# A change to a kernel

A Trainium2 kernel in Tile. Each change is traced through the code before it is run; then its result is given, and at the end why.

## The inputs

From the reference program:

~~~python
D_MODEL = 1024
BATCH = 1
SEQ = 256
DEPTH = 2
HY_WIDTH = D_MODEL // 4
HY_GROUPS = 4
ATT_WIDTH = D_MODEL // 2
ATT_HEADS = 4
ATT_HEAD_DIM = ATT_WIDTH // (2 * ATT_HEADS)
POOL_WINDOWS = (2, 4, 8, 16)
POOL_WIDTH = D_MODEL - HY_WIDTH - ATT_WIDTH
POOL_GROUP = POOL_WIDTH // len(POOL_WINDOWS)
IN_WIDTH = 3 * HY_WIDTH + 3 * ATT_WIDTH + POOL_WIDTH
ROPE_THETA = 500000.0
ROPE_DIM = ATT_HEAD_DIM // 4
Q_BLOCK = 128
HY_EMB = 33
HY_BANDS = (HY_EMB - 1) // 2
HY_FILTER_HIDDEN = 64
HY_DECAY_TARGET = 1e-2
HY_FAST_DECAY = 0.3
HY_SLOW_DECAY = 1.5
HY_SHIFT = 0.0
N_GROUPS = 4
EXPERTS_PER_GROUP = 4
N_EXPERTS = N_GROUPS * EXPERTS_PER_GROUP
TOP_K_IN_GROUP = 2
D_EXPERT = 256
PLE_DIM = 256
LN_EPS = 1e-5
RMS_EPS = 1e-5
DN_ALPHA = (2 * DEPTH) ** 0.25
DN_BETA = (8 * DEPTH) ** -0.25
MEM_LEN = 256
N_MIXERS = 2
N_LAYERS_A = (DEPTH + 1) // 2
N_LAYERS_B = DEPTH // 2
MEM_HEADS = 4
MEM_HEAD_DIM = 128
MEM_W = MEM_HEADS * MEM_HEAD_DIM
CHUNK = 128
A_WIDTH = D_MODEL
def setup_inputs(seed=0):
    out = dict(first_inputs(seed))
    for name, value in second_inputs(seed + 1).items():
        if name != "x":
            out[name + "_2"] = value
    return out
def setup_inputs(seed=0):
    import zlib
    import numpy as np
    out = dict(_drawn_inputs(seed))
    spreads = {}
    factors = {'moe_bgf': 3.57,
     'ple_bg': 3.264,
     'mem_norm_g_2': 2.699,
     'mem_qn_g_2': 3.821,
     'mem_kn_g_2': 4.442,
     'b_q_norm_g_2': 5.398,
     'b_qn_g_2': 4.496,
     'b_kn_g_2': 5.039,
     'moe_b_expert_2': 5.022}
    for name, (base, spread) in spreads.items():
        noise = np.random.default_rng([zlib.crc32(name.encode()), seed]).standard_normal(out[name].shape)
        drawn = base * np.exp(spread * noise) if base else spread * noise
        out[name] = jnp.asarray(drawn.astype(out[name].dtype))
    for name, factor in factors.items():
        out[name] = (out[name] * factor).astype(out[name].dtype)
    return out
~~~

## The kernel

This version passes the check below. Parts that the changes do not touch are left out, as marked.

~~~python
import math
from contextlib import ExitStack, nullcontext
import numpy as np
import concourse.bass as bass
import concourse.tile as tile
from concourse import mybir
from concourse.bass import ds
from concourse._compat import with_exitstack
from concourse.masks import make_identity
F32 = mybir.dt.float32
F32R = mybir.dt.float32r
BF16 = mybir.dt.bfloat16
I32 = mybir.dt.int32
AF = mybir.ActivationFunctionType
OP = mybir.AluOpType
AX = mybir.AxisListType.X
# ... lines 17 to 25 left out
NG = 4
# ... lines 27 to 89 left out
def _layout(items, axis):
    off, where = 0, {}
    for n, v in items:
        where[n] = (off, v.shape[axis])
        off += v.shape[axis]
    return where, off
def _consts():
# ... lines 97 to 99 left out
    fw = np.concatenate([np.cos(ang), -np.sin(ang)], axis=1)
    fw[:, 256] = 1.0 - 2.0 * (np.arange(T) % 2)
    iv = np.concatenate([np.cos(ang.T) * 2.0, -np.sin(ang.T) * 2.0], axis=0)
# ... lines 103 to 108 left out
    zz = np.concatenate([t01, np.cos(wpos * bands), -np.sin(wpos * bands)], axis=-1).astype(np.float32)
# ... lines 110 to 121 left out
    rc = np.concatenate([cs, cs], axis=1)
    rs = np.concatenate([-sn, sn], axis=1)
# ... lines 124 to 139 left out
def _stream(inp):
# ... lines 141 to 145 left out
    for i in range(DEPTH):
        w = g["w_in"][i]
        w = np.concatenate([w[:, 0:768], w[:, 2304:2560], w[:, 768:2304]], axis=1)
# ... lines 149 to 159 left out
        for e in range(E1):
            add(f"x1{i}{e}", _tiles(np.concatenate([g["moe_w1"][i, e], g["moe_w3"][i, e]], axis=1), 0, 512, 4))
            add(f"x1{i}{e}d", _tiles(g["moe_w2"][i, e], 0, D, 2))
    for i in range(DEPTH):
# ... lines 164 to 168 left out
        else:
# ... lines 170 to 173 left out
            add("bin2", np.concatenate([w320, np.zeros((2, 128, 2048 - 1280), np.float32)], axis=2))
            w = g["b_w_q_up_2"][0].reshape(512, 8, 192)
            w = np.concatenate([w[:, :, :128].reshape(512, 1024), w[:, :, 128:].reshape(512, 512)], axis=1)
# ... lines 177 to 183 left out
        for e in range(E2):
            add(f"x2{i}{e}", _tiles(np.concatenate([g["moe_w_gate_2"][i, e], g["moe_w_up_2"][i, e]], axis=1), 0, 512, 4))
            add(f"x2{i}{e}d", _tiles(g["moe_w_down_2"][i, e], 0, D, 2))
    where, off = {}, 0
    for n, c in names:
        where[n] = (off, c)
        off += c
    return where, np.concatenate(parts, axis=0)
def pack(inp):
    g = {k: _np(v) for k, v in inp.items()}
    A, L = {}, {}
    A["x"] = g["x"].reshape(T, D)
    A["mem"] = g["mem_2"].reshape(T, D)
    A["pT"] = np.stack([g["p"][i, 0].T.reshape(2, 128, T).transpose(1, 0, 2).reshape(128, 512) for i in range(DEPTH)])
    A["pos"] = g["positions_2"].reshape(2, 128).T
    ri = _row_items(inp)
    L["row"], _ = _layout(ri, 0)
    A["row"] = np.concatenate([v for _, v in ri]).reshape(1, -1)
    c1, c2 = _consts()
    L["c1"], _ = _layout(c1, 1)
    A["c1"] = np.concatenate([v for _, v in c1], axis=1)
    pc = c2 + _vec_items(inp)
    L["pc"], _ = _layout(pc, 1)
    A["pc"] = np.concatenate([v for _, v in pc], axis=1)
    A["r1"] = np.stack([_tiles(np.concatenate([g["moe_wgc"][i], g["moe_wgf"][i]], axis=1), 0, 20, 8)[0] for i in range(DEPTH)])
    A["r2"] = np.stack([_tiles(np.concatenate([g["moe_w_group_2"][i], g["moe_w_expert_2"][i]], axis=1), 0, 36, 8)[0] for i in range(DEPTH)])
    f = np.zeros((128, 128 + 128 + 512), np.float32)
    for i in range(DEPTH):
        r = slice(64 * i, 64 * i + 64)
        f[:33, r] = g["hy_fw1"][i]
        f[r, 128 + 64 * i:192 + 64 * i] = g["hy_fw2"][i]
        f[r, 256:] = g["hy_fw3"][i]
    A["fil"] = f
    pw = np.zeros((DEPTH, 128, 2, 128), np.float32)
    for i in range(DEPTH):
        for q in range(4):
            s = (q % 2) * 64
            pw[i, s:s + 64, q // 2, s:s + 64] = g["pool_w"][i, q]
    A["plw"] = pw.reshape(DEPTH, 128, 256)
    A["ws"] = g["a_w_s_2"][0].transpose(2, 0, 1).reshape(128, 1024)
    L["w"], A["w"] = _stream(inp)
    A = {k: np.ascontiguousarray(v) for k, v in A.items()}
    return A, L
class Parts:
    def __init__(self, k, n, name):
        self.n = n
        if n <= 4:
            t = k.s8([128, 2, 4, 256], name, F32R)
            self.t = [(t[:, 0], t[:, 1])]
            self.per = 4
        else:
            a, b = k.s8([128, 8, 256], name + "h", F32R), k.s8([128, 8, 256], name + "l", F32R)
            self.t = [(a[:, 0:4], b[:, 0:4]), (a[:, 4:8], b[:, 4:8])]
            if n > 8:
                t = k.s8([128, 2, 4, 256], name + "x", F32R)
                self.t.append((t[:, 0], t[:, 1]))
    def hi(self, k, s=slice(None)):
        return self.t[k // 4][0][:, k % 4, s]
    def lo(self, k, s=slice(None)):
        return self.t[k // 4][1][:, k % 4, s]
    def hir(self, k0, k1, s=slice(None)):
        return self.t[k0 // 4][0][:, k0 % 4:(k1 - 1) % 4 + 1, s]
    def lor(self, k0, k1, s=slice(None)):
        return self.t[k0 // 4][1][:, k0 % 4:(k1 - 1) % 4 + 1, s]
def a2(a):
    return a.rearrange("p (a b) -> p a b", a=2)
def a4(a):
    return a.rearrange("p (a b) -> p a b", a=4)
def a8(a):
    return a.rearrange("p (a b) -> p a b", a=8)
def flat(a):
    return a.rearrange("p a b -> p (a b)")
class DiffAttention:
    def __init__(self, k, i, qkT, vv, nlam, lam_init, EX, AT, cat):
        self.k, self.i, self.qkT, self.vv, self.nlam, self.lam_init = k, i, qkT, vv, nlam, lam_init
        self.EX, self.AT, self.cat = EX, AT, cat
        self.sm = [k.sb([128, 2, 4], "asm", bufs=2) for _ in range(2)]
        self.cf = [k.sb([128, 4, 4], "acf", bufs=2) for _ in range(2)]
        self.po = [None, None]
    def scores(self, qt, hp):
        k, nc, v = self.k, self.k.nc, self.k.nc.vector
        qs = slice(qt * 128, (qt + 1) * 128)
# ... lines 266 to 275 stand in the diff
                nc.scalar.activation(ex[:, z, c, :], sc[c][:, z * 256:(z + 1) * 256], AF.Exp, bias=nm[:, c, z:z + 1], accum_out=sm[:, c, h:h + 1])
        hs = slice(2 * hp, 2 * hp + 2)
        v.reciprocal(cf[:, 0, hs], sm[:, 1, hs])
        v.scalar_tensor_tensor(cf[:, 0, hs], cf[:, 0, hs], self.nlam, sm[:, 0, hs], op0=OP.mult, op1=OP.mult)
        for z in range(2):
            h = 2 * hp + z
            v.scalar_tensor_tensor(ex[:, z, 0, :], ex[:, z, 1, :], cf[:, 0, h:h + 1], ex[:, z, 0, :], op0=OP.mult, op1=OP.add)
    def values(self, qt, hp):
        k, nc = self.k, self.k.nc
        ex = self.EX[:, hp]
        aT = self.AT[:, hp].rearrange("p (a b c) -> p a b c", a=2, b=2)
        pt = k.ps()
        for z in range(2):
            for kc in range(2):
                k.transp(pt[:, (z * 2 + kc) * 128:(z * 2 + kc + 1) * 128], ex[:, z, 0, kc * 128:(kc + 1) * 128])
        nc.scalar.activation(aT, pt.rearrange("p (a b c) -> p a b c", a=2, b=2), AF.Copy)
        if hp == 0:
            self.po[qt] = k.ps()
        for z in range(2):
            h = 2 * hp + z
            for kc in range(2):
                k.mm(self.po[qt][:, h * 128:(h + 1) * 128], aT[:, z, kc, :], self.vv[:, kc, h * 128:(h + 1) * 128], h == 0 and kc == 0)
    def norm(self, qt):
        k, nc, v = self.k, self.k.nc, self.k.nc.vector
        qs = slice(qt * 128, (qt + 1) * 128)
        sm, cf, cat = self.sm[qt], self.cf[qt], self.cat
        on = a4(self.AT[:, 2 + qt])
        p4 = a4(self.po[qt])
        nc.scalar.activation(on, p4, AF.Square)
        v.reduce_sum(cf[:, 1, :], on, axis=AX)
        v.reciprocal(cf[:, 2, :], sm[:, 0, :])
        v.tensor_mul(cf[:, 1, :], cf[:, 1, :], cf[:, 2, :])
        v.scalar_tensor_tensor(cf[:, 1, :], cf[:, 1, :], 1.0 / 128.0, cf[:, 2, :], op0=OP.mult, op1=OP.mult)
        v.tensor_scalar(cf[:, 1, :], cf[:, 1, :], LN_EPS, -1.0, op0=OP.add, op1=OP.mult)
        k.rsqrt(cf[:, 3, :], cf[:, 1, :], 4)
        v.scalar_tensor_tensor(cf[:, 3, :], cf[:, 3, :], 1.0 - self.lam_init, cf[:, 2, :], op0=OP.mult, op1=OP.mult)
        v.tensor_mul(on, p4, cf[:, 3, :, None].to_broadcast([128, 4, 128]))
        pt = k.ps()
        for h in range(4):
            k.transp(pt[:, h * 128:(h + 1) * 128], on[:, h, :])
        q = a4(pt)
        g_ = k.vec(f"subg{self.i}")
        for c in (2, 4):
            a = slice(c - 2, c)
            nc.scalar.activation(cat.hir(c, c + 2, qs), q[:, a], AF.Copy, scale=g_)
            v.scalar_tensor_tensor(cat.lor(c, c + 2, qs), q[:, a], g_, cat.hir(c, c + 2, qs).bitcast(F32), op0=OP.mult, op1=OP.subtract)
class HyenaPool:
    def __init__(self, k, i, plw, Y):
        self.k, self.i, self.plw, self.Y = k, i, plw, Y
        HY = k.s8([128, 4, 2, 256], "HY")
        self.uc, self.vx = [HY[:, n] for n in range(3)], HY[:, 3]
        self.pinv, self.PL = k.pinv, k.PL
    def project(self, hT, work):
        k, nc, v, g = self.k, self.k.nc, self.k.nc.vector, self.k.nc.gpsimd
        up, s2, s4 = [self.PL[:, n] for n in range(3)]
        for b in (1, 0):
            pp = k.proj_T(f"win{self.i}{b}", hT, KD, {c: w for (z, c), w in work.items() if z == b})
            for c in range(4):
                q = pp[c // 2][:, (c % 2) * 256:(c % 2 + 1) * 256]
                n = b * 4 + c
                if n < 6:
                    y = self.uc[n // 2][:, n % 2, :]
                    nc.scalar.activation(y, q, AF.Identity, bias=k.vec(f"cb{self.i}", n), scale=k.vec(f"cw{self.i}1", n))
                    v.scalar_tensor_tensor(y[:, 1:], q[:, :255], k.vec(f"cw{self.i}0", n), y[:, 1:], op0=OP.mult, op1=OP.add)
                    v.scalar_tensor_tensor(y[:, :255], q[:, 1:], k.vec(f"cw{self.i}2", n), y[:, :255], op0=OP.mult, op1=OP.add)
                else:
                    nc.scalar.activation(up[:, n - 6, 8:264], q, AF.Copy)
        g.tensor_add(s2[:, :, 1:271], up[:, :, 0:270], up[:, :, 1:271])
        g.tensor_add(s4[:, :, 2:270], s2[:, :, 1:269], s2[:, :, 3:271])
        g.tensor_add(s2[:, 1, 4:268], s4[:, 1, 2:266], s4[:, 1, 6:270])
        g.tensor_add(s4[64:128, 1, 8:264], s2[64:128, 1, 4:260], s2[64:128, 1, 12:268])
        g.tensor_mul(s2[0:64, 0, 8:264], s2[0:64, 0, 8:264], self.pinv[0:64, 0])
        g.tensor_mul(s2[64:128, 0, 8:264], s4[64:128, 0, 8:264], self.pinv[64:128, 0])
        g.tensor_mul(s2[0:64, 1, 8:264], s2[0:64, 1, 8:264], self.pinv[0:64, 1])
        g.tensor_mul(s2[64:128, 1, 8:264], s4[64:128, 1, 8:264], self.pinv[64:128, 1])
        self.pm = s4[:, :, 0:256]
        g.tensor_sub(self.pm, s2[:, :, 8:264], up[:, :, 8:264])
        v.tensor_mul(self.vx, self.uc[2], self.uc[1])
    def transform(self):
        k, nc = self.k, self.k.nc
# ... lines 356 to 360 left out
        nc.scalar.activation(vt, a2(p), AF.Copy)
# ... lines 362 to 367 left out
    def finish(self, filt, cat):
# ... lines 369 to 374 left out
        v.tensor_mul(Y[:, 0:2], a2(pr), F[:, 0])
        v.tensor_mul(tm, a2(pi), F[:, 1])
        v.memset(tm[0:1, 0, :], 0.0)
        v.tensor_sub(Y[:, 0:2], Y[:, 0:2], tm)
        v.tensor_mul(Y[:, 2:4], a2(pr), F[:, 1])
        tm = uc[1]
        v.tensor_mul(tm, a2(pi), F[:, 0])
# ... lines 382 to 392 left out
        k.split(vx, cat.hir(0, 2), cat.lor(0, 2))
        p = k.ps()
        po = up[:, :, 0:256]
        for c in range(2):
            k.mm(p[:, c * 256:(c + 1) * 256], plw[:, c, :], pm[:, c, :], c == 0)
            v.tensor_scalar(po[:, c], p[:, c * 256:(c + 1) * 256], k.vec(f"plb{self.i}", c), k.vec(f"pls{self.i}", c), op0=OP.add, op1=OP.mult)
        k.split(po, cat.hir(6, 8), cat.lor(6, 8))
class Kern:
    def __init__(self, ctx, tc, I, L, out):
        self.tc, self.nc, self.I, self.L, self.out = tc, tc.nc, I, L, out
        mk = lambda name, bufs=1, **k: ctx.enter_context(tc.tile_pool(name=name, bufs=bufs, **k))
# ... lines 404 to 409 left out
        self.after, self.last = None, None
    def const(self, shape, dt=F32, name=None):
        return self.cpool.tile(shape, dt, name=name)
    def sb(self, shape, name, dt=F32, bufs=1):
        return self.spool.tile(shape, dt, name=name, tag=name, bufs=bufs)
    def tmp(self, n):
        return self.spool.tile([128, 384], F32, name="tmp", tag="tmp", bufs=4)[:, :n]
    def s8(self, shape, name, dt=F32):
        return self.bpool.tile(shape, dt, name=name, tag="s8", bufs=NS)
    def pp(self):
        return self.ppool.tile([128, 512], F32, name="pp", tag="pp")
    def ps(self):
        return self.ppool.tile([128, 512], F32, name="pa", tag="pa")
# ... lines 423 to 493 left out
    def mm(self, out, lhsT, rhs, start):
        with self.behind(self.after):
            self.last = self.nc.tensor.matmul(out, lhsT, rhs, start=start, stop=True, skip_group_check=True)
# ... lines 497 to 500 left out
    def split(self, x, hi, lo):
        self.nc.scalar.activation(hi, x, AF.Copy)
        self.nc.vector.tensor_sub(lo, x, hi.bitcast(F32))
    def transp(self, out, x):
        self.nc.tensor.transpose(out, x, self.ident[:x.shape[0], :x.shape[0]])
    def proj(self, name, xT, kn, n=512):
        pp = [self.pp(), self.pp()]
        for k in range(kn):
            wh, wl = self.w_split(name, k // 4, (k % 4) * n, n)
            for t in range(2):
                ts = slice(t * 128, (t + 1) * 128)
                self.mm3(pp[t][:, :n], xT.hi(k, ts), xT.lo(k, ts), wh, wl, k == 0)
        return pp
    def proj_T(self, name, xT, kn, work={}):
        pp = [self.pp(), self.pp()]
        for k in range(kn):
# ... lines 517 to 521 left out
            for c in range(4):
                sl = slice(c * 128, (c + 1) * 128)
# ... lines 524 to 536 left out
    def out_proj(self, name, cat, order, onto=None, hooks={}, tail=4):
        pp = onto or [[self.pp(), self.pp()] for _ in range(2)]
        n_ = len(order)
        def chunk(i, t, w, ns=(0, 1)):
            ts = slice(t * 128, (t + 1) * 128)
            k = order[i]
            for n in ns:
                self.mm3(pp[t][n], cat.hi(k, ts), cat.lo(k, ts), w[n][0], w[n][1], i == 0 and not onto)
# ... lines 545 to 559 left out
    def rsqrt(self, y, x, n, cols=False):
        v = self.nc.vector
        t = self.sb([128, 16], "nwt", bufs=2)[:, :n]
# ... lines 563 to 565 left out
        for c in f:
            if cols:
                for j in range(n):
                    q = slice(j, j + 1)
# ... lines 570 to 575 left out
    def sums(self, t, pieces, st=None, last=False):
        st = self.sb([128, 2, 2, 6], "bst", bufs=2) if st is None else st
# ... lines 578 to 580 left out
    def stats(self, st, m, eps):
        v = self.nc.vector
        mv = self.sb([128, 6, 2], "bmv", bufs=2)
# ... lines 584 to 589 left out
    def rms_row(self, st, m, t, dst, given=None):
        v = self.nc.vector
        mv = self.sb([128, 5], "rmv", bufs=4)
# ... lines 593 to 601 left out
    def to_T(self, src, n, out, gname):
        nc = self.nc
        for k in range(0, n, 2):
# ... lines 605 to 608 left out
            for kk in range(2):
                q = p[:, kk * 256:(kk + 1) * 256]
                g = self.vec(gname, k + kk)
                nc.scalar.activation(out.hi(k + kk), q, AF.Copy, scale=g)
# ... lines 613 to 623 left out
    def head_scale(self, dst, ss, n, dim, mul):
        v = self.nc.vector
        t = self.sb([128, 16], "hsc", bufs=2)[:, :n]
# ... lines 627 to 630 left out
    def setup(self):
        nc, I = self.nc, self.I
# ... lines 633 to 648 left out
        self.identb = self.const([128, 128], BF16, name="identb")
        nc.gpsimd.tensor_copy(self.identb, self.ident)
# ... lines 651 to 666 left out
    def prep_loads(self):
        nc, I = self.nc, self.I
# ... lines 669 to 673 left out
        self.causb = self.const([128, 128], BF16, name="causb")
        nc.gpsimd.tensor_copy(self.causb, self.sm[:, 1664:1792])
        self.pos = self.sb([128, 2], "posi", I32)
        nc.sync.dma_start(self.pos, I["pos"])
    def small_loads(self):
        nc, I = self.nc, self.I
# ... lines 680 to 687 left out
        self.table("win", a2(z2[:, 1024:1536]))
    def lambdas(self):
# ... lines 690 to 695 left out
        for i in range(DEPTH):
            v.reduce_sum(ls[:, i, 0:2], lt[:, i], axis=AX)
        nc.scalar.activation(ls[:, :, 2:4], ls[:, :, 0:2], AF.Exp)
# ... lines 699 to 707 left out
    def ln_hat(self, st, src=None):
        mv = self.stats(st, 2, LN_EPS)
        for t in range(2):
            for n in range(2):
# ... lines 712 to 715 left out
                else:
                    self.nc.scalar.activation(y, x, AF.Identity, bias=mv[:, 4, t:t + 1], scale=mv[:, 3, t:t + 1])
# ... lines 718 to 720 left out
    def ln_gain(self, t, gb, e, s=slice(None)):
# ... lines 722 to 724 left out
    def ln_T(self, gain, shift):
        nc, v = self.nc, self.nc.vector
        hT = Parts(self, KD, "hT")
        for k in range(0, KD, 2):
# ... lines 729 to 732 left out
            for kk in range(2):
                x, q = self.tmp(256), slice(k + kk, k + kk + 1)
                nc.scalar.activation(x, p[:, kk * 256:(kk + 1) * 256], AF.Identity, bias=shift[:, q], scale=gain[:, q])
# ... lines 736 to 738 left out
    def filters(self, i):
# ... lines 740 to 746 left out
        wn, x, h2 = a2(z2[:, 1024:1536]), z2[:, 1536:1792], z2[:, 1792:2048]
        rn = self.sb([128, 4], "frn", bufs=2)
# ... lines 749 to 760 left out
        r = slice(64 * i, 64 * i + 64)
# ... lines 762 to 778 left out
        for s in range(2):
# ... lines 780 to 784 left out
            nc.scalar.activation(FX[:, s], a2(p), AF.Copy)
# ... lines 786 to 791 left out
    def mix1(self, i, hT, gb, work):
# ... lines 793 to 801 left out
        def qkv(b):
            pp = self.proj(f"win{i}{b + 2}", hT, KD)
            for t in range(2):
# ... lines 805 to 818 left out
                nc.scalar.activation(qkT[:, b, :, t * 128:(t + 1) * 128], a4(p), AF.Copy, scale=0.125 if b == 0 else 1.0)
# ... lines 820 to 829 left out
        cat = Parts(self, 8, "cat")
        H.finish(self.filt, cat)
        EX = self.s8([128, 2, 2, 2, 256], "EX")
        AT = self.s8([128, 4, 512], "AT")
        A = DiffAttention(self, i, qkT, vv, nlam, lam_init, EX, AT, cat)
# ... lines 835 to 847 left out
        return cat
    def hyena_tables(self):
        self.FI = self.s8([128, 2, 1024], "FI")
        self.fw, self.iv = a2(self.FI[:, 0]), a4(self.FI[:, 1])
# ... lines 852 to 862 left out
    def router(self, E, ws, rbias, hT, cap):
# ... lines 864 to 870 left out
        nc.scalar.activation(lt, p[:, :256], AF.Identity, bias=self.vec(rbias))
# ... lines 872 to 882 left out
    def route(self, E, cap):
        A = self.sb([128, 64], "rA", BF16)[:, :2 * E]
        G = self.sb([128, 64], "rG")[:, :2 * E]
        return dict(A=a2(A), G=a2(G), E=E, cap=cap, ns=E * cap, D=[], late=[], row=None)
    def choose(self, r, t0, t1, c, X, after=None):
# ... lines 888 to 898 left out
        m, ex = take(nt, 8), take(nt, NG)
# ... lines 900 to 902 left out
        def first_max(dst, src, mx, kv):
            _, a, b = src.shape
            km = take(a, 1)
            v.reduce_max(mx, src, axis=AX)
            v.tensor_tensor(kv, src, bc(mx, b), op=OP.is_equal)
            v.tensor_mul(kv, kv, self.key[:, None, 8 - b:8].to_broadcast([128, a, b]))
            v.reduce_max(km, kv, axis=AX)
# ... lines 910 to 918 left out
        def gates():
            v.tensor_sub(ex, c, bc(m[:, :, 0:1], NG))
            nc.scalar.activation(ex, ex, AF.Exp)
            v.reduce_sum(m[:, :, 1:2], ex, axis=AX)
            v.reciprocal(m[:, :, 1:2], m[:, :, 1:2])
            v.tensor_sub(em[0], em[1], em[0])
            v.tensor_mul(em[0], em[0], gc)
            v.reduce_sum(m[:, :, 4:5], groups(em[0][:, :, 0]), axis=AX)
            nc.scalar.activation(m[:, :, 4:5], m[:, :, 4:5], AF.Exp)
            v.tensor_scalar(m[:, :, 5:6], m[:, :, 4:5], 1.0, None, op0=OP.add)
            v.reciprocal(m[:, :, 5:6], m[:, :, 5:6])
# ... lines 930 to 936 left out
    def places(self, r, t0, t1, pc=None):
# ... lines 938 to 951 left out
        def most():
            mx = self.sb([128, 1], "omx")
            v.reduce_max(mx, pc[:, 2 * E:3 * E], axis=AX)
# ... lines 955 to 957 left out
    def slots(self, r, b, tiles=(0, 1)):
# ... lines 959 to 968 left out
    def overflow(self, r, th, tl, pre, affine, xT, y, pz):
# ... lines 970 to 972 left out
        with self.tc.If(r["over"] > cap, preferred_fallthrough_block=False):
            for k in range(0, KD, 2):
# ... lines 975 to 980 left out
                for kk in range(2):
                    q, gain = p[:, kk * 256:(kk + 1) * 256], self.vec(affine[0], k + kk)
                    if affine[1] is None:
                        nc.scalar.activation(xT[:, k + kk, :], q, AF.Copy, scale=gain)
                    else:
                        nc.scalar.activation(xT[:, k + kk, :], q, AF.Identity, bias=self.vec(affine[1], k + kk), scale=gain)
            go = a2(self.tmp(2 * E))
# ... lines 988 to 990 left out
                v.tensor_mul(go, go, r["row"][:, 0, :, None].to_broadcast([128, 2, E]))
            ctr = self.sb([128, 1], "octr")
            v.memset(ctr, 1.0)
            with self.tc.For_i(0, E, 1) as e:
                oh = a2(self.tmp(2 * E))
# ... lines 996 to 998 left out
                v.reduce_sum(gs, oh, axis=AX)
# ... lines 1000 to 1010 left out
                for t in range(2):
                    a = self.tmp(256)
                    nc.scalar.activation(a, pp[t][:, 0:256], AF.Silu, scale=1.0 if r["row"] is None else r["row"][:, 0, t:t + 1])
# ... lines 1014 to 1025 left out
    def combine_prep(self, r):
# ... lines 1027 to 1029 left out
        row = r["row"]
# ... lines 1031 to 1040 left out
        S = [a[:, z] for a in st for z in range(2)]
# ... lines 1042 to 1057 left out
        v.reduce_sum(gs[:, 0], gm, axis=AX)
        r["S"], r["gate"] = S, gs[:, 0]
        if row is not None:
            v.reduce_sum(gs[:, 1], p[:, :, 2 * ne:w], axis=AX)
            v.tensor_mul(gs[:, 0], gs[:, 0], gs[:, 1])
            r["factor"] = gs[:, 1]
    def gather_mm(self, p, r, th, tl, b, k, tiles=(0, 1)):
# ... lines 1065 to 1069 left out
    def experts(self, r, th, tl, pre, affine, y=None, each=None, later=(0, 1), begun={}):
# ... lines 1071 to 1076 left out
        def gather(b):
# ... lines 1078 to 1080 left out
            for k in range(0, KD, 2):
# ... lines 1082 to 1087 left out
                if shift is None:
                    nc.scalar.activation(xg[:, k, :], p[:, :256], AF.Copy, scale=self.vec(gain, k))
                    v.tensor_scalar(xg[:, k + 1, :], p[:, 256:], self.vec(gain, k + 1), None, op0=OP.mult)
                else:
                    nc.scalar.activation(xg[:, k, :], p[:, :256], AF.Identity, bias=self.vec(shift, k), scale=self.vec(gain, k))
# ... lines 1093 to 1104 left out
        def turn(j):
            pg = pgs.pop(j)
            a = self.tmp(256)
            nc.scalar.activation(a, pg[:, 0:256], AF.Silu, scale=1.0 if r["row"] is None else r["factor"][:, j:j + 1])
# ... lines 1109 to 1112 left out
            aT = a2(self.tmp(256))
            nc.scalar.activation(aT, a2(pt[:, :256]), AF.Copy)
            aTs[j] = aT
        parts = {}
        def down(j, q):
# ... lines 1118 to 1129 left out
            self.split(py[:, :c], yh[:, :c], yl[:, :c])
# ... lines 1131 to 1133 left out
        def combine(j, qs):
            c = width(j)
            for z in range(2):
                for q in qs:
# ... lines 1138 to 1181 left out
    def first(self):
# ... lines 1183 to 1195 left out
        for i in range(DEPTH):
            self.stage(f"1{i}", 0)
            cat = self.mix1(i, hT, gb, {(1, 1): filt, (1, 3): filt, (1, 5): filt, (1, 7): filt, (0, 1): filt} if i == 0 else {})
            gb = self.ln_rows(f"ln1{i}")
            self.stage(f"1{i}", 1)
            po = self.out_proj(f"wout{i}", cat, [0, 1, 6, 7, 2, 3, 4, 5])
# ... lines 1202 to 1205 left out
            for t in range(2):
                for n in range(2):
                    s = slice(n * 512, (n + 1) * 512)
                    v.scalar_tensor_tensor(h[:, t, s], h[:, t, s], ALPHA, po[t][n], op0=OP.mult, op1=OP.add)
# ... lines 1210 to 1218 left out
            for t in range(2):
                for x in range(2):
                    s = slice(x * 512, (x + 1) * 512)
                    self.split(h[:, t, s], th[:, t, s], tl[:, t, s])
# ... lines 1223 to 1256 left out
    def ple_inputs(self, i, PB):
        nc, v = self.nc, self.nc.vector
        pT = a2(PB[:, 2])
        pw = self.s8([128, 2, D], "pw")
        w = self.w_get(f"wp{i}", 0)
        for t in range(2):
            for n in range(2):
# ... lines 1264 to 1266 left out
                nc.scalar.activation(pw[:, t, n * 512:(n + 1) * 512], p, AF.Copy, scale=0.5)
        return pw
    def ple(self, i, hT, PB, pw, gb):
        nc, v, h = self.nc, self.nc.vector, self.h
        for n in range(2):
            pp = self.proj(f"wg{i}{n}", hT, KD)
            s = slice(n * 512, (n + 1) * 512)
            for t in range(2):
                z = PB[:, 3]
                v.tensor_add(z, pp[t], PB[:, n])
                nc.scalar.activation(z, z, AF.Tanh, scale=0.5)
                v.scalar_tensor_tensor(pw[:, t, s], z, 1.0, pw[:, t, s], op0=OP.add, op1=OP.mult)
        def stream():
            for n in range(2):
                s = slice(n * 512, (n + 1) * 512)
# ... lines 1282 to 1285 left out
    def rms(self, src, dst, given=None):
        st = None
        r = self.sb([128, 2], "rmr", bufs=4)
# ... lines 1289 to 1291 left out
        for t in range(2):
            for n, x in enumerate(src[t]):
                if n == 0:
                    self.nc.vector.tensor_scalar(dst[t][n], x, r[:, t:t + 1], None, op0=OP.mult)
                else:
                    self.nc.scalar.activation(dst[t][n], x, AF.Copy, scale=r[:, t:t + 1])
# ... lines 1298 to 1306 left out
    def mem_prep(self, mT):
        nc, v = self.nc, self.nc.vector
        kv = self.s8([128, 2, 1024], "kv")
        self.kmT, self.vm = a4(kv[:, 0]), a2(kv[:, 1])
# ... lines 1311 to 1313 left out
        for t in range(2):
            sq, kx = z[:, t, 0], z[:, t, 1]
            nc.scalar.activation(sq, a4(pk[t]), AF.Square)
            st = self.sb([128, 2, 4], "mst", bufs=2)
            v.reduce_sum(st[:, 0, :], sq, axis=AX)
# ... lines 1319 to 1326 left out
    def mem_queries(self, i, name, hT, row, given=None):
        nc, v = self.nc, self.nc.vector
        qg = self.sb([128, 1], "qg", bufs=2)
# ... lines 1330 to 1335 left out
        for c in range(2):
            nc.scalar.activation(sq[:, 2 * c:2 * c + 2, :], a2(pp[c]), AF.Square)
            nc.scalar.activation(qT[:, 2 * c:2 * c + 2, :], a2(pp[c]), AF.Copy, scale=qg)
# ... lines 1339 to 1342 left out
        rq = self.sb([128, 2, 8], "mrq", bufs=2)
# ... lines 1344 to 1350 left out
    def mem_attention(self, q, cat, c0):
# ... lines 1352 to 1354 left out
        MX = self.s8([128, 4, 2, 256], "MX")
        for hp in range(2):
            pT = MP[:, hp]
            for t in range(2):
                ts = slice(t * 128, (t + 1) * 128)
                p = self.ps()
                for z in range(2):
                    self.mm(p[:, z * 256:(z + 1) * 256], qT[:, 2 * hp + z, ts], self.kmT[:, 2 * hp + z, :], z == 0)
                r = rq[:, t * 4 + 2 * hp:t * 4 + 2 * hp + 2]
                nm = self.sb([128, 3, 2], "mnm", bufs=4)
                v.tensor_reduce(nm[:, 0, :], a2(p), axis=AX, op=OP.max, negate=True)
                v.tensor_mul(nm[:, 0, :], nm[:, 0, :], r)
                ex = MX[:, 2 * hp + t]
                pt = self.ps()
                for z in range(2):
                    nc.scalar.activation(ex[:, z, :], p[:, z * 256:(z + 1) * 256], AF.Exp, bias=nm[:, 0, z:z + 1], scale=r[:, z:z + 1], accum_out=nm[:, 1, z:z + 1])
                v.reciprocal(nm[:, 2, :], nm[:, 1, :])
                for z in range(2):
                    v.tensor_scalar(ex[:, z, :], ex[:, z, :], nm[:, 2, z:z + 1], None, op0=OP.mult)
                    for kc in range(2):
                        self.transp(pt[:, (z * 2 + kc) * 128:(z * 2 + kc + 1) * 128], ex[:, z, kc * 128:(kc + 1) * 128])
                nc.scalar.activation(pT[:, :, :, ts], pt.rearrange("p (a b c) -> p a b c", a=2, b=2), AF.Copy)
            po = self.ps()
            for z in range(2):
                h = 2 * hp + z
                for kc in range(2):
                    self.mm(po[:, z * 256:(z + 1) * 256], self.vm[:, kc, h * 128:(h + 1) * 128], pT[:, z, kc, :], z == 0 and kc == 0)
            k = c0 + 2 * hp
            self.split(a2(po), cat.hir(k, k + 2), cat.lor(k, k + 2))
# ... lines 1384 to 1399 left out
    def gmlp(self, hT, cat, row, given):
# ... lines 1401 to 1404 left out
        for b in range(2):
            pp = self.proj(f"ain{2 + b}", hT, KD)
            for t in range(2):
                nc.scalar.activation(vv[:, t, b * 512:(b + 1) * 512], pp[t], AF.Gelu, scale=row[:, 0, t:t + 1])
# ... lines 1409 to 1421 left out
        for b in range(2):
            pp = self.proj_T(f"ain{b}", hT, KD)
            for c in range(2):
                u = uT[:, 4 * b + 2 * c:4 * b + 2 * c + 2, :]
                v.tensor_mul(u, a2(pp[c]), rb[:, None, :].to_broadcast([128, 2, 256]))
                nc.scalar.activation(u, u, AF.Gelu)
        GM = self.s8([128, 2, 2, 256], "GM")
        for g in range(0, 8, 2):
# ... lines 1430 to 1434 left out
            for z in range(2):
                v.scalar_tensor_tensor(a2(m[:, z, :]), a2(p[:, z * 256:(z + 1) * 256]), self.vec("alng", g + z),
                                       bt[:, g + z, None, :].to_broadcast([128, 2, 128]), op0=OP.mult, op1=OP.add)
            v.tensor_mul(m, m, uT[:, g:g + 2, :])
            self.split(m, cat.hir(g, g + 2), cat.lor(g, g + 2))
        self.mem_attention(q, cat, 8)
# ... lines 1441 to 1471 left out
    def mla(self, hT, cat, row):
        nc, v = self.nc, self.nc.vector
        tq, tk = self.rot
        qg = self.sb([128, 1], "qg", bufs=2)
# ... lines 1476 to 1488 left out
        mq = self.mem_queries(1, "bin0", hT, row)
        ks = self.sb([128, 3, 2, 8], "kss")
        W = self.s8([128, 4, 512], "W")
        sq = a2(self.tmp(128))
        v.tensor_mul(sq, kr, kr)
        krm = self.sb([128, 2, 1], "krm")
        v.reduce_sum(krm, sq, axis=AX)
        krr = self.spool.tile([128, 160], F32, name="krr", tag="rGHL", bufs=1)[:, :128].rearrange("p (a b) -> p a b", a=2)
        self.rotate((krr[:, :, 0:32], krr[:, :, 32:64]), (kr[:, :, 0:32], kr[:, :, 32:64]), [tk[:, :, j, :] for j in range(4)], [128, 2, 32])
        knT = self.s8([128, 8, 256], "knT")
        RT = self.s8([128, 2, 4, 256], "RT")
        qrT, krT = RT[:, 0], RT[:, 1]
        def up2(name, n):
            pz = [self.pp(), self.pp()]
            for k in range(2):
                wh, wl = self.w_split(name, 0, k * 1024 + n * 512, 512)
                for t in range(2):
                    ts = slice(t * 128, (t + 1) * 128)
                    self.mm3(pz[t], kT.hi(k, ts), kT.lo(k, ts), wh, wl, k == 0)
            return pz
        def keys(n):
            pz = up2("kup", n)
            for t in range(2):
                nc.scalar.activation(W[:, 2 * n + t, :], pz[t], AF.Copy)
            for t in range(2):
                for h in range(4):
                    nc.scalar.activation(self.tmp(128), W[:, 2 * n + t, h * 128:(h + 1) * 128], AF.Square, accum_out=ks[:, 0, n, t * 4 + h:t * 4 + h + 1])
            v.tensor_add(a2(ks[:, 1, n]), a2(ks[:, 0, n]), krm.to_broadcast([128, 2, 4]))
            self.head_scale(ks[:, 2, n], ks[:, 1, n], 8, 192.0, 1.0)
            for t in range(2):
                kx = a4(W[:, 2 * n + t])
                v.tensor_mul(kx, kx, ks[:, 2, n, t * 4:t * 4 + 4, None].to_broadcast([128, 4, 128]))
                p = self.ps()
                for h in range(4):
                    self.transp(p[:, h * 128:(h + 1) * 128], kx[:, h, :])
                nc.scalar.activation(knT[:, 4 * n:4 * n + 4, t * 128:(t + 1) * 128], a4(p), AF.Copy)
        qs = self.sb([128, 3, 2, 8], "qss")
        qnT = self.s8([128, 8, 256], "qnT")
        V = self.s8([128, 4, 512], "W")
        def queries(n):
            pp = self.proj_T(f"qup{n}", cT, 4)
            pz = self.ps()
            for c in range(2):
                sq, h = a2(V[:, c]), 4 * n + 2 * c
                nc.scalar.activation(sq, a2(pp[c]), AF.Square)
                if c == 0:
                    nc.scalar.activation(qnT[:, h:h + 2, :], a2(pp[c]), AF.Copy, scale=qg)
                else:
                    v.tensor_scalar(qnT[:, h:h + 2, :], a2(pp[c]), qg, None, op0=OP.mult)
                for t in range(2):
                    for z in range(2):
                        o = t * 4 + 2 * c + z
                        self.mm(pz[:, o:o + 1], sq[:, z, t * 128:(t + 1) * 128], self.ones, o == 0)
            v.tensor_copy(qs[:, 0, :, 4 * n:4 * n + 4], a2(pz[:, 0:8]))
        keys(0)
        queries(0)
        keys(1)
        queries(1)
        pp = self.proj("qup2", cT, 4)
        for t in range(2):
            sq, qx = V[:, t], V[:, 2 + t]
            nc.scalar.activation(sq, pp[t], AF.Square)
            v.reduce_sum(qs[:, 1, t, :], a8(sq), axis=AX)
            x, y = a8(pp[t]), a8(qx)
            self.rotate((y[:, :, 0:32], y[:, :, 32:64]), (x[:, :, 0:32], x[:, :, 32:64]), [tq[:, t, j, :] for j in range(4)], [128, 8, 32])
            p = self.ps()
            for c in range(4):
                self.transp(p[:, c * 128:(c + 1) * 128], qx[:, c * 128:(c + 1) * 128])
            nc.scalar.activation(qrT[:, :, t * 128:(t + 1) * 128], a4(p), AF.Copy)
        v.tensor_add(qs[:, 0], qs[:, 0], qs[:, 1])
        self.head_scale(flat(qs[:, 2]), flat(qs[:, 0]), 16, 192.0, 192.0 ** -0.5)
        for t in range(2):
            kx = a8(V[:, t])
            v.tensor_mul(kx.rearrange("p (n h) d -> p n h d", n=2), krr[:, t, None, None, :].to_broadcast([128, 2, 4, 64]),
                         ks[:, 2, :, t * 4:t * 4 + 4, None].to_broadcast([128, 2, 4, 64]))
            p = self.ps()
            for c in range(4):
                self.transp(p[:, c * 128:(c + 1) * 128], flat(kx[:, 2 * c:2 * c + 2, :]))
            nc.scalar.activation(krT[:, :, t * 128:(t + 1) * 128], a4(p), AF.Copy)
        vv = self.s8([128, 2, D], "vv")
# ... lines 1569 to 1585 stand in the diff
                e = a2(LX[:, hp % 2, t * 256:t * 256 + 2 * w])
                for z in range(2):
                    nc.scalar.activation(e[:, z, :], p[:, z * w:(z + 1) * w], AF.Exp, bias=nm[:, 0, z:z + 1], scale=r[:, z:z + 1], accum_out=nm[:, 1, z:z + 1])
                v.reciprocal(nm[:, 2, :], nm[:, 1, :])
                for z in range(2):
# ... lines 1591 to 1600 stand in the diff
                self.transp(pt[:, 256:384], ex[hp, 1][:, z, 128:256])
                pT = self.tmp(384)
# ... lines 1603 to 1609 stand in the diff
            pz = up2("vup", n)
            for t in range(2):
                nc.scalar.activation(vv[:, t, n * 512:(n + 1) * 512], pz[t], AF.Copy)
        for hp in range(4):
            values(hp)
            if hp < 2:
                scores(hp + 2)
        self.mem_attention(mq, cat, 8)
    def second(self, gb):
        nc, v, g = self.nc, self.nc.vector, self.nc.gpsimd
        gp = self.sb([128, 2, KD], "gp")
        for j, x in enumerate("gb"):
            v.tensor_mul(gp[:, j], self.vecs(f"l2{x}1"), self.vecs("n1g0"))
        y = None
        for i in range(DEPTH):
            row = self.sb([128, 2, 2], "row", bufs=2)
            if i == 0:
                hT = self.ln_T(gp[:, 0], gp[:, 1])
                def given():
                    for t in range(2):
                        for s in (slice(0, 512), slice(512, 1024)):
                            self.ln_gain(t, gb, v, s)
                    self.row_squares(row)
            else:
                for t in range(2):
                    self.keep(y, t)
                hT = Parts(self, KD, "hT")
                self.to_T([self.h[:, 0], self.h[:, 1]], KD, hT, f"n1g{i}")
                for t in range(2):
                    self.row_factors(row, t, self.halves(t))
            W, bias = self.router_loads_2(i)
            self.stage(f"2{i}", 0)
            cat = Parts(self, 12, "cat")
            if i == 0:
                self.gmlp(hT, cat, row, given)
            else:
                self.mla(hT, cat, row)
            self.router_weights_2(i, W)
            self.stage(f"2{i}", 1)
            y = self.residual(g)
            yT = self.s8([128, KD, 256], "yT")
            row = self.sb([128, 2, 2], "row", bufs=2)
            l = a2(self.sb([128, 72], "rl"))
            r = self.route(E2, CAP2)
            r["row"] = row
            def rows(t):
                self.keep(y, t, True)
                return self.row_factors(row, t, y[t])
            def turn(t):
                ts = slice(t * 128, (t + 1) * 128)
                for n in range(2):
                    p = self.ps()
                    for c in range(4):
                        k = 4 * n + c
                        self.transp(p[:, c * 128:(c + 1) * 128], self.h[:, t, k * 128:(k + 1) * 128])
                    if n == 0 and t == 0:
                        v.tensor_copy(yT[:, 4 * n:4 * n + 4, ts], a4(p))
                    else:
                        nc.scalar.activation(yT[:, 4 * n:4 * n + 4, ts], a4(p), AF.Copy)
            def logits(t):
                ts = slice(t * 128, (t + 1) * 128)
                p = self.ps()[:, :NG + E2]
                for k in range(KD):
                    self.mm(p, yT[:, k, ts], W[:, k, :], k == 0)
                v.scalar_tensor_tensor(l[:, t], p, row[:, 0, t:t + 1], bias, op0=OP.mult, op1=OP.add)
            def choice(t, after=None):
                self.choose(r, t, t + 1, l[:, t, :NG], l[:, t, NG:], after)
            parts = []
            def split(t):
                if t == 0:
                    parts.extend([self.s8([128, 2, D], "th", F32R), self.s8([128, 2, D], "tl", F32R)])
                th, tl = parts
                for n in range(2):
                    s = slice(n * 512, (n + 1) * 512)
                    nc.scalar.activation(th[:, t, s], self.h[:, t, s], AF.Copy)
                    g.tensor_sub(tl[:, t, s], self.h[:, t, s], th[:, t, s].bitcast(F32))
            def turned():
                turn(0)
                split(0)
            self.out_proj("aout" if i == 0 else "bout", cat, list(range(12)), y, {0: lambda: rows(0), HK[0]: turned, HK[1]: lambda: logits(0)})
# ... lines 1690 to 1696 left out
            split(1)
# ... lines 1698 to 1710 left out
        for q in range(4):
            s, u = slice(q * 256, (q + 1) * 256), slice(q % 2 * 256, (q % 2 + 1) * 256)
# ... lines 1713 to 1718 left out
    def keep(self, y, t, one=False):
        for n in range(2):
            s = slice(n * 512, (n + 1) * 512)
# ... lines 1722 to 1725 left out
    def row_factors(self, row, t, pieces):
        st = self.sb([128, 2, 2, 6], "bst", bufs=2)
# ... lines 1728 to 1731 left out
    def row_squares(self, row):
        nc, v = self.nc, self.nc.vector
        m = self.sb([128, 3, 2], "rsq")
        for t in range(2):
            p = self.ps()
            for n in range(2):
                nc.scalar.activation(p, self.h[:, t, n * 512:(n + 1) * 512], AF.Square, accum_out=m[:, t, n:n + 1])
# ... lines 1739 to 1742 left out
    def router_loads_2(self, i):
        R = NG + E2
        W = self.sb([128, KD, R], "rw2")
# ... lines 1746 to 1773 left out
    I = {k: nc.dram_tensor(f"in_{k}", a.shape, mybir.dt.from_np(a.dtype), kind="ExternalInput").ap() for k, a in A.items()}
# ... lines 1775 to 1779 left out
~~~

## The check

Each version is built for the chip and then run in the instruction-level simulator with its race detector on. The run must end, and the outputs must be finite and agree with the reference within bounds. A version can fail by a data race, a semaphore race, a deadlock, NaN or inf, wrong values, a read of memory that it has not written, or a refusal by the build. The simulator fills memory that was never written with NaN and refuses most reads of bytes that still belong to an earlier tile. Tile gives a tile its slot at its first write; tiles of one tag take their slots in the order in which the code first writes them, while other ready work may be reordered; a deadlock over slots is found when the kernel is built.

## Change 1, to the kernel above

~~~diff
--- before.py
+++ after.py
@@ -266,10 +266,11 @@
         sc = [k.ps(), k.ps()]
         ex, sm, cf = self.EX[:, hp], self.sm[qt], self.cf[qt]
         nm = k.sb([128, 2, 2], "anm", bufs=4)
-        for c in range(2):
-            for z in range(2):
+        for z in range(2):
+            for c in range(2):
                 h = 2 * hp + z
                 k.mm(sc[c][:, z * 256:(z + 1) * 256], self.qkT[c * 64:(c + 1) * 64, 0, h, qs], self.qkT[c * 64:(c + 1) * 64, 1, h, :], z == 0)
+        for c in range(2):
             v.tensor_reduce(nm[:, c, :], a2(sc[c]), axis=AX, op=OP.max, negate=True)
             for z in range(2):
                 h = 2 * hp + z
@@ -1569,17 +1570,21 @@
         LX = self.s8([128, 2, 1024], "LX")
         ex = {}
         def scores(hp):
-            par, quad = hp % 2, hp // 2
+            ps = [self.ps(), self.ps()]
             for t in range(2):
                 w = (t + 1) * 128
-                ts = slice(t * 128, (t + 1) * 128)
-                p = self.ps()
                 for z in range(2):
-                    h = 4 * quad + par + 2 * z
-                    self.mm(p[:, z * w + t * 128:(z + 1) * w], self.identb, self.causb, z == 0)
-                    self.mm(p[:, z * w:(z + 1) * w], qnT[:, h, ts], knT[:, h, 0:w], False)
-                    self.mm(p[:, z * w:(z + 1) * w], qrT[par * 64:(par + 1) * 64, h // 2, ts], krT[par * 64:(par + 1) * 64, h // 2, 0:w], False)
-                r = qs[:, 2, t, 4 * quad + par:4 * quad + par + 3:2]
+                    self.mm(ps[t][:, z * w + t * 128:(z + 1) * w], self.identb, self.causb, z == 0)
+                for z in range(2):
+                    self.mm(ps[t][:, z * w:(z + 1) * w], qnT[:, 2 * hp + z, t * 128:(t + 1) * 128], knT[:, 2 * hp + z, 0:w], False)
+            for t, z in ((0, 0), (1, 1), (0, 1), (1, 0)):
+                w = (t + 1) * 128
+                zs = slice(z * 64, (z + 1) * 64)
+                self.mm(ps[t][:, z * w:(z + 1) * w], qrT[zs, hp, t * 128:(t + 1) * 128], krT[zs, hp, 0:w], False)
+            for t in range(2):
+                w = (t + 1) * 128
+                p = ps[t]
+                r = qs[:, 2, t, 2 * hp:2 * hp + 2]
                 nm = self.sb([128, 3, 2], "lnm", bufs=4)
                 v.tensor_reduce(nm[:, 0, :], a2(p[:, :2 * w]), axis=AX, op=OP.max, negate=True)
                 v.tensor_mul(nm[:, 0, :], nm[:, 0, :], r)
@@ -1591,10 +1596,9 @@
                     v.tensor_scalar(e[:, z, :], e[:, z, :], nm[:, 2, z:z + 1], None, op0=OP.mult)
                 ex[hp, t] = e
         def values(hp):
-            par, quad = hp % 2, hp // 2
             po = self.pp()
             for z in range(2):
-                h = 4 * quad + par + 2 * z
+                h = 2 * hp + z
                 pt = self.ps()
                 self.transp(pt[:, 0:128], ex[hp, 0][:, z, :])
                 self.transp(pt[:, 128:256], ex[hp, 1][:, z, 0:128])
@@ -1603,7 +1607,7 @@
                 nc.scalar.activation(pT, pt[:, 0:384], AF.Copy)
                 self.mm(po[:, z * 256:(z + 1) * 256], vv[:, 0, h * 128:(h + 1) * 128], pT[:, 0:256], z == 0)
                 self.mm(po[:, z * 256 + 128:(z + 1) * 256], vv[:, 1, h * 128:(h + 1) * 128], pT[:, 256:384], False)
-            self.split(a2(po), cat.t[quad][0][:, par::2, :], cat.t[quad][1][:, par::2, :])
+            self.split(a2(po), cat.hir(2 * hp, 2 * hp + 2), cat.lor(2 * hp, 2 * hp + 2))
         scores(0)
         scores(1)
         for n in range(2):
~~~

### Trace

1. The hunks in diff order.
- H1, `DiffAttention.scores`: the matmul loops are swapped to z outer, c inner. `tensor_reduce` and the Exp move to a second c loop. It touches PSUM tiles `sc[0]`, `sc[1]` (tag "pa"), the `qkT` row halves and `nm`.
- H2, `mla.scores`: both PSUM tiles `ps[0]`, `ps[1]` (tag "pa") are taken at the top. The heads become `2*hp+z`. Mask, nope and rope matmuls are regrouped. The rope rows become `zs = z*64:(z+1)*64` and the rope column index becomes `hp`. `r` becomes `qs[:, 2, t, 2*hp:2*hp+2]`.
- H3, `values`: `h = 2*hp+z`, used to index `vv`.
- H4: the destination of `split` becomes `cat.hir/lor(2*hp, 2*hp+2)`.

2. H1, written-bits. The order is now (z0,c0) into sc[0][0:256] with start, (z0,c1) into sc[1][0:256] with start, (z1,c0) into sc[0][256:512], (z1,c1) into sc[1][256:512]. Does any start clear a bank after its other half was written? Each bank's only start is its first write. The z1 writes find cleared bits and overwrite, so all 512 columns of both banks are written once before the reduce.

3. H1, row tiles. The operands start at partition `c*64`, so c=0 is row tile 0 and c=1 is row tile 64. Bank sc[0] receives only row tile 0 and bank sc[1] only row tile 64. Neighbouring matmuls of different row tiles write different live tiles, hence different banks. No conflict arises here.

4. H1, slots. Before the change, sc[1] could take a slot after sc[0] had been read. Now, in the written order, sc[0]'s z1 matmul follows sc[1]'s first write on TensorE, so in that order two "pa" slots are held at once, on top of `self.po[qt]`, which lives from `values(qt,0)` to `norm(qt)`. The `bufs` of `ppool` and the call order of `scores`, `values` and `norm` are in left-out lines, so the count cannot be formed. The printed `values` already holds `po[qt]` and `pt` together, which shows only that two slots exist. This stays an unsettled side risk.

5. H2, head mapping. `qrT[:, c]` is the transpose of `qx[:, c*128:(c+1)*128]`, with 64 columns per head. Head 2c therefore lies on partitions 0:64 and head 2c+1 on partitions 64:128. `krT` is built from `kx[:, 2c:2c+2, :]` in the same layout. For h = 2hp+z the column index is h//2 = hp and the rows are z*64. For hp=0 these are heads 0 and 1; for hp=3, heads 6 and 7 at `qrT[zs, 3]`. `qnT[:, 2hp+z]`, `knT[:, 2hp+z]` and `r = qs[:,2,t,2hp:2hp+2]` name the same two heads. The indices agree and stay within 8 heads.

6. H2, written-bits for t=0 (w=128). Mask z0 writes ps[0][0:128] with start, and mask z1 writes [128:256] onto cleared bits. Nope z0 and z1 add onto both ranges, and rope adds again. Each range ends as mask + nope + rope.

7. H2, written-bits for t=1 (w=256). Mask z0 writes ps[1][128:256] with start, and mask z1 writes [384:512]. Nope z0 covers [0:256]: it overwrites 0:128 and adds on 128:256. Nope z1 covers [256:512]: it overwrites 256:384 and adds on 384:512. Rope adds over all of it. The start on ps[1] clears only its own bank, so ps[0]'s open sums survive. All outputs span 128 partitions. The arithmetic is right.

8. H2, row tiles in the rope loop. The operands `qrT[zs, ...]` and `krT[zs, ...]` have K=64 and start at partition 0 or 64. The four matmuls in program order are:
- m1: (t0,z0), row tile 0, bank ps[0], columns 0:128
- m2: (t1,z1), row tile 64, bank ps[1], columns 256:512
- m3: (t0,z1), row tile 64, bank ps[0], columns 128:256
- m4: (t1,z0), row tile 0, bank ps[1], columns 0:256

Bank ps[0] is now written from row tiles 0 and 64 (m1, m3), and so is bank ps[1] (m2, m4). In the old code `par` was fixed per call, so each bank saw a single 64-row tile, which is why the heads were paired as `4*quad+par+2z`. The change removes that property.

9. Is m1 ordered against m3 by a wait? Both run on TensorE and write disjoint columns. Tile gives two TensorE instructions queue order only and does not guard two row tiles writing one bank. The printed `mm` adds only `self.behind(self.after)`. The body of `behind` is left out, and the changed lines never set `self.after`. No printed line places a semaphore between m1 and m3, or between m2 and m4. The Trainium skill, "PSUM — Partial Sum Buffer", states that different row tiles may not access one bank at the same time, that software must synchronise them, and that such writes into one bank and quadrant raised the collision error. A different address in the bank does not avoid it. All four outputs cover every quadrant.

10. Does the chosen order separate them anyway? The argument would run as follows: m3 shares its row tile with m2, so m3 follows m2, and m2 ends after m1. The Trainium skill, "TensorE: Matmul & The Clock Gate", states that matmuls start and end in program order and that different row groups run concurrently a few ns apart. It also says that back-to-back matmuls overlap one's drain with the next one's fill, so sharing a row tile does not mean waiting for completion. For m1/m3, m2 streams 256 columns against m1's 128, which leaves some time margin but no ordering edge. For m2/m4, m4 sits on row tile 0, free since m1, and only m3 (128 columns, queued behind m2 on row tile 64) lies between them. m4 can start right after m3 starts, while m2's last columns are still draining into ps[1]. Start order does not rule that overlap out. The pair is unsynchronised for every hp from 0 to 3.

11. H2, slots. In the written order ps[0] and ps[1] are now live together, because ps[0]'s rope matmuls follow ps[1]'s first write. In `mla`, `po` is tag "pp", and the earlier "pa" tiles (`p`, `pz`) have their last reads earlier in the code. `values` holds one `pt` at a time. With two slots, scores(1) waits for the Exp reads of scores(0), which depend on nothing later. No cycle forms.

12. H3 and H4. `vv[:, kc, h*128:(h+1)*128]` with h = 2hp+z matches `ex[hp,t][:, z]`. `hir(2,4)` gives `t[0][0][:, 2:4]`, `hir(4,6)` gives `t[1][0][:, 0:2]` and `hir(6,8)` gives `t[1][0][:, 2:4]`, each of shape [128,2,256] like `a2(po)`. Chunks 0 to 7 are each written once, in head order. The use of `LX[:, hp % 2, ...]` is unchanged, and `values(hp)` still precedes `scores(hp+2)`.

13. Weighing. Indices, shapes and written-bits are right in all hunks. The slot need in step 4 cannot be decided from the printed lines. The fault that follows from printed code lies in steps 8 to 10: two row tiles write one PSUM bank with no wait between them, separated by a single matmul, first at `scores(0)` of `mla`. A pass would require that one intervening matmul count as ordering. The forecast is a PSUM bank conflict reported as a data race.

Verdict before the run: it fails with a data race (chance of passing: 40 in 100).

### Result

The version failed with a data race.

~~~text
PsumBankConflict: PSUM bank conflict (core 0): PE WRITE(pa_8973) and the earlier PE WRITE(pa_8973) both use PSUM bank 3, partitions 0-31, and nothing orders them: the earlier instruction is PE instruction #4179 and engine PE is only synchronized with PE instructions through #4166. PSUM collision: two Tensor Engine matmuls from different row tiles (stationary operands at SBUF partitions 0 and 64, tiling mode 64x128) write the same PSUM bank quadrant (partitions 0-127 and 0-127) without ordering. The PE array runs different row tiles of one tiling mode concurrently; on trn2 this is NRT error 1004 (PSUM_COLLISION) at 4 or more fp32 columns per matmul and silently wrong sums at 1-2 columns.
Prior Instruction I-8983 :  PE Matmult wait:S[Activation_49]>=784 out=[dt.float32@pa_8973_set:[[512, 128], [1, 128]]] in=[dt.float32@RT_8568_set+1024:[[2048, 64], [1, 128]], dt.float32@RT_8568_set:[[2048, 64], [1, 128]]] start_tensor_calc=False stop_tensor_calc=True tile_size=(64, 128) tile_position=(0, 0) 
Current Instruction I-8985 :  PE Matmult out=[dt.float32@pa_8973_set+128:[[512, 128], [1, 128]]] in=[dt.float32@RT_8568_set+132096:[[2048, 64], [1, 128]], dt.float32@RT_8568_set+131072:[[2048, 64], [1, 128]]] start_tensor_calc=False stop_tensor_calc=True tile_size=(64, 128) tile_position=(64, 0)  update:S[PE_49]+=11
~~~

## Trying a fix

Step 9 found it, as pair m1/m3. I-8983 writes columns 0:128 of pa_8973 from `tile_position=(0, 0)`, and I-8985 writes 128:256 from `(64, 0)`. The wait reaches only #4166, before #4179. Giving each bank one z, hence one row tile, also cures m2/m4.

~~~diff
--- before.py
+++ after.py
@@ -1575,21 +1575,21 @@
                 w = (t + 1) * 128
                 for z in range(2):
-                    self.mm(ps[t][:, z * w + t * 128:(z + 1) * w], self.identb, self.causb, z == 0)
+                    self.mm(ps[z][:, t * 256:t * 256 + 128], self.identb, self.causb, t == 0)
                 for z in range(2):
-                    self.mm(ps[t][:, z * w:(z + 1) * w], qnT[:, 2 * hp + z, t * 128:(t + 1) * 128], knT[:, 2 * hp + z, 0:w], False)
+                    self.mm(ps[z][:, t * 128:t * 128 + w], qnT[:, 2 * hp + z, t * 128:(t + 1) * 128], knT[:, 2 * hp + z, 0:w], False)
             for t, z in ((0, 0), (1, 1), (0, 1), (1, 0)):
                 w = (t + 1) * 128
                 zs = slice(z * 64, (z + 1) * 64)
-                self.mm(ps[t][:, z * w:(z + 1) * w], qrT[zs, hp, t * 128:(t + 1) * 128], krT[zs, hp, 0:w], False)
+                self.mm(ps[z][:, t * 128:t * 128 + w], qrT[zs, hp, t * 128:(t + 1) * 128], krT[zs, hp, 0:w], False)
             for t in range(2):
                 w = (t + 1) * 128
-                p = ps[t]
                 r = qs[:, 2, t, 2 * hp:2 * hp + 2]
                 nm = self.sb([128, 3, 2], "lnm", bufs=4)
-                v.tensor_reduce(nm[:, 0, :], a2(p[:, :2 * w]), axis=AX, op=OP.max, negate=True)
+                for z in range(2):
+                    v.tensor_reduce(nm[:, 0, z:z + 1], ps[z][:, t * 128:t * 128 + w], axis=AX, op=OP.max, negate=True)
                 v.tensor_mul(nm[:, 0, :], nm[:, 0, :], r)
                 e = a2(LX[:, hp % 2, t * 256:t * 256 + 2 * w])
                 for z in range(2):
-                    nc.scalar.activation(e[:, z, :], p[:, z * w:(z + 1) * w], AF.Exp, bias=nm[:, 0, z:z + 1], scale=r[:, z:z + 1], accum_out=nm[:, 1, z:z + 1])
+                    nc.scalar.activation(e[:, z, :], ps[z][:, t * 128:t * 128 + w], AF.Exp, bias=nm[:, 0, z:z + 1], scale=r[:, z:z + 1], accum_out=nm[:, 1, z:z + 1])
                 v.reciprocal(nm[:, 2, :], nm[:, 1, :])
                 for z in range(2):
~~~

Rope rows 0:64 write only `ps[0]` and rows 64:128 only `ps[1]`. Each bank holds t=0 in 0:128 and t=1 in 128:384; its mask at t=0 starts it, and the t=1 mask fills 256:384 without a start. Two "pa" tiles are live, as before. New is that VectorE reads t=1 from a bank ScalarE reads for t=0, a pair Tile serializes. A hidden later fault is the remaining, smaller risk. Chance of passing: 91 in 100.

The patched version passed the check.

The run confirms that one row tile per bank clears the message, that no second fault was hidden behind it, and that the split t=0/t=1 columns give right values; it was not run on a chip. The patch cures the fault and adds no wait between matmuls. It keeps the head pairing and the rope order, and gives up one reduce over both heads per `t` for two.

## Why change 1 failed

The deciding rule is in the Trainium skill, "PSUM — Partial Sum Buffer": different row tiles may not access one bank at the same time, and software must synchronise them. Before the change `par`, fixed per call, kept the 64-row matmuls of each bank on one row tile.

On a chip an overlap at 128 columns raises error 1004 by that page; whether these pairs overlap across one intervening matmul is not settled there and was not run.

The trace in hindsight. Steps 8 and 9 decided it, and the fault showed in `scores(0)` as step 13 forecast. Step 10 pressed m2/m4 harder and allowed m1/m3 "some time margin"; the checker counts only ordering and stopped at m1/m3, so m2/m4 was not reported.

Steps 4 and 9 rested on left-out lines, and step 11 assumed two slots. The runs settle them: the build found no slot deadlock, the patched version keeps the swapped `DiffAttention.scores` loops and two `self.ps()` tiles, and the message shows that `behind` placed no wait that orders m3 after m1.

To carry over. When matmuls whose operands span 64 or 32 rows are regrouped, list for each PSUM tile the start partitions of the operands that write it. Two row tiles of one tiling mode that write one bank and quadrant need separate PSUM tiles, a wait or an explicit drain; disjoint columns and one matmul in between do not order them.
